# A change to a kernel

A Trainium2 kernel in raw Bass. Each change is traced through the code before it is run; then its result is given, and at the end why.

## The inputs

From the reference program:

~~~python
D_MODEL = 1024
BATCH = 1
SEQ = 512
DEPTH = 4
CHUNK = 64
N_MIXERS = 3
CONV_A_WIDTH = 31
CONV_C_WIDTH = 3
SGU_BLOCK = 128
SGU_HEADS = 8
SGU_WIDTH = 2 * D_MODEL
SGU_GROUP = SGU_WIDTH // SGU_HEADS
D_FF = -(-8 * D_MODEL // (3 * 256)) * 256
D_PLE = 256
ALPHA = (2 * DEPTH) ** 0.25
BETA = (8 * DEPTH) ** -0.25
LN_EPS = 1e-5
N_A = (DEPTH + 2) // 3
N_B = (DEPTH + 1) // 3
N_C = DEPTH // 3
kernel_name = "interleaved_conv_sgu_shortconv_deepnorm_trunk"
_drawn_inputs = setup_inputs
def setup_inputs(seed: int = 0) -> dict:
    key = jax.random.key(seed)
    ks = jax.random.split(key, 32)
    f32 = jnp.float32
    def nrm(k, shape, scale):
        return jax.random.normal(k, shape, f32) * scale
    D, E = D_MODEL, SGU_WIDTH
    return {
        "x": nrm(ks[0], (BATCH, SEQ, D), 1.0),
        "p": nrm(ks[1], (DEPTH, BATCH, SEQ, D_PLE), 1.0),
        "a_w_pw1": nrm(ks[2], (N_A, D, 2 * D), D ** -0.5),
        "a_b_pw1": nrm(ks[3], (N_A, 2 * D), 0.02),
        "a_w_dw": nrm(ks[4], (N_A, CONV_A_WIDTH, D), CONV_A_WIDTH ** -0.5),
        "a_b_dw": nrm(ks[5], (N_A, D), 0.02),
        "a_ln_g": 1.0 + nrm(ks[6], (N_A, D), 0.02),
        "a_ln_b": nrm(ks[7], (N_A, D), 0.02),
        "a_w_pw2": nrm(ks[8], (N_A, D, D), BETA * D ** -0.5),
        "b_w_in": nrm(ks[9], (N_B, D, 2 * E), D ** -0.5),
        "b_b_in": nrm(ks[10], (N_B, 2 * E), 0.02),
        "b_ln_g": 1.0 + nrm(ks[11], (N_B, E), 0.02),
        "b_ln_b": nrm(ks[12], (N_B, E), 0.02),
        "b_w_s": nrm(ks[13], (N_B, SGU_HEADS, SGU_BLOCK, SGU_BLOCK), SGU_BLOCK ** -0.5),
        "b_b_s": 1.0 + nrm(ks[14], (N_B, SGU_HEADS, SGU_BLOCK), 0.02),
        "b_w_out": nrm(ks[15], (N_B, E, D), BETA * E ** -0.5),
        "c_w_in": nrm(ks[16], (N_C, D, 3 * D), D ** -0.5),
        "c_w_conv": nrm(ks[17], (N_C, CONV_C_WIDTH, D), CONV_C_WIDTH ** -0.5),
        "c_w_out": nrm(ks[18], (N_C, D, D), BETA * D ** -0.5),
        "ln1_g": 1.0 + nrm(ks[19], (DEPTH, D), 0.02),
        "ln1_b": nrm(ks[20], (DEPTH, D), 0.02),
        "ln2_g": 1.0 + nrm(ks[21], (DEPTH, D), 0.02),
        "ln2_b": nrm(ks[22], (DEPTH, D), 0.02),
        "ffn_w_gate": nrm(ks[23], (DEPTH, D, D_FF), D ** -0.5),
        "ffn_w_up": nrm(ks[24], (DEPTH, D, D_FF), D ** -0.5),
        "ffn_w_down": nrm(ks[25], (DEPTH, D_FF, D), BETA * D_FF ** -0.5),
        "ple_w_gate": nrm(ks[26], (DEPTH, D, D), D ** -0.5),
        "ple_w_proj": nrm(ks[27], (DEPTH, D_PLE, D), D_PLE ** -0.5),
        "ple_norm_g": 1.0 + nrm(ks[28], (DEPTH, D), 0.02),
    }
def setup_inputs(seed=0):
    import zlib
    import numpy as np
    out = dict(_drawn_inputs(seed))
    spreads = {}
    factors = {'a_b_pw1': 8.0,
     'a_b_dw': 8.0,
     'a_ln_g': 54.896,
     'a_ln_b': 55.532,
     'b_b_in': 8.0,
     'b_ln_g': 64.0,
     'b_ln_b': 64.0,
     'b_b_s': 64.0,
     'ple_norm_g': 3.228,
     'ln1_g': 3.374,
     'ln1_b': 3.429,
     'ln2_g': 3.327,
     'ln2_b': 3.459}
    for name, (base, spread) in spreads.items():
        noise = np.random.default_rng([zlib.crc32(name.encode()), seed]).standard_normal(out[name].shape)
        drawn = base * np.exp(spread * noise) if base else spread * noise
        out[name] = __import__('jax').numpy.asarray(drawn.astype(out[name].dtype))
    for name, factor in factors.items():
        out[name] = (out[name] * factor).astype(out[name].dtype)
    return out
~~~

## The kernel

This version passes the check below. Parts that the changes do not touch are left out, as marked.

~~~python
from contextlib import ExitStack
import concourse.bass as bass
from concourse import mybir
ALU = mybir.AluOpType
ACT = mybir.ActivationFunctionType
F32 = mybir.dt.float32
F32R = mybir.dt.float32r
P = 128
BANK = 512
D_MODEL = 1024
SEQ = 512
DEPTH = 4
CHUNK = 64
X_COLS = 256
# ... lines 15 to 23 stand in the diff
D_FF = 2816
D_PLE = 256
ALPHA = (2 * DEPTH) ** 0.25
EPS = 1e-5
DT = D_MODEL // P
FT = D_FF // P
ET = SGU_WIDTH // P
TT = SEQ // P
PAD = TAPS_A - 1
UK = 2
RING = 6
TILES = 4
LEAD = 4
HALF = SEQ // 2
SKEW = 4
AHEAD = RING - SKEW
class Group:
    def __init__(self, stage, index, g, unit, units, mark):
        self.stage, self.index, self.g, self.unit, self.units, self.mark = stage, index, g, unit, units, mark
        self.tail_g, self.whole = g, None
# ... lines 44 to 47 left out
    def end(self):
        return self.mark + self.units - 1 + TILES
class Stage:
    def __init__(self, kind, layer, k_tiles):
        self.kind, self.layer, self.k_tiles = kind, layer, k_tiles
        self.groups = []
        self.src0 = self.gate0 = self.prod0 = self.norm = self.apply = self.out0 = None
def plan():
    stages, freed = [], {}
    at = {"unit": 0, "g": 0, "mark": 0, "x": DT, "gate": 0, "prod": 0, "halves": 0, "apply": 0, "whole": 0}
    def stage(kind, layer, k_tiles, n_groups, source=DT, skip=None, first=0):
# ... lines 59 to 61 left out
        s.gate0, s.prod0 = at["gate"], at["prod"]
# ... lines 63 to 98 left out
    def write(s, tiles=DT):
        s.out0 = at["x"]
        at["x"] += tiles
    for layer in range(DEPTH):
# ... lines 103 to 129 left out
        stage("ffn_out", layer, FT, 1)
        stage("ple_proj", layer, D_PLE // P, 2)
# ... lines 132 to 147 stand in the diff
    for s in stages:
        by_kind[s.kind, s.layer] = s
    ctx = ExitStack()
    with ctx:
        base = [nc.sbuf_base]
        def sb(name, words, dt=F32):
            at = -(-base[0] // 32) * 32
            base[0] = at + 4 * words
            return nc.alloc_sbuf_tensor_at(name, [P, words], dt, offset=at), at
        def also(name, words, dt, at):
            return nc.alloc_sbuf_tensor_at(name, [P, words], dt, offset=at)
        raw, raw_at = sb("raw", RING * UK * BANK)
        w_lo = also("w_lo", RING * UK * BANK, F32R, raw_at)
        w_hi, _ = sb("w_hi", RING * UK * BANK, F32R)
# ... lines 162 to 174 stand in the diff
        ident, _ = sb("ident", P)
        ones, _ = sb("ones", P)
        ones_r, _ = sb("ones_r", P, F32R)
        small, _ = sb("small", 128)
# ... lines 179 to 183 left out
        def tiles(t, m, n=1, width=SEQ):
            return t[:, m * width:(m + n) * width]
        def tile3(t, m, n, width=SEQ):
            return tiles(t, m, n, width).rearrange("p (n s) -> p n s", n=n)
        def many(ap, n):
            return ap.rearrange("p (o w) -> p o w", o=1).broadcast_to([P, n, ap.shape[1]])
        def bank(g, j, n=1):
            b = (g % 2) * TILES + j
            return psum[:, b * BANK:(b + n) * BANK]
        def banks3(g, j, n):
            return bank(g, j, n).rearrange("p (n s) -> p n s", n=n)
        def hcol(ap, h):
            return ap[:, h * HALF:(h + 1) * HALF]
# ... lines 197 to 221 left out
        def col(name, vec, m=0):
            c = ROW0[name] + vec * DT + m
            return prm[:, c:c + 1]
        HL = FT
        CONV_AT = 8 * SEQ
        CW = PAD + SEQ
        conv_x = h_f32[:, CONV_AT:CONV_AT + DT * CW].rearrange("p (m s) -> p m s", m=DT)
        CONV_Y = HL + 8
        PROJ, PROJ_SQ = DT, 0
        V_BIAS, ROW_SUM, B_S, W_T, W_S = HL + 10, HL + 14, HL + 16, HL + 18, HL + 20
# ... lines 232 to 234 left out
        pt_hi, pt_lo = tiles(a_hi, 4, 2), tiles(a_hi, 6, 2)
        x_in = a_f32[:, 0:TT * D_MODEL]
        v = a_f32[:, 0:TT * SGU_WIDTH].rearrange("p (t e) -> p t e", t=TT)
# ... lines 238 to 263 stand in the diff
            if f < MIX_FIRST:
                return tiles(h_lo, ROW_SUM - HL + f)
            return tiles(h_hi, f - MIX_FIRST) if f < MIX_FIRST + DT else tiles(h_lo, f - MIX_FIRST - DT)
# ... lines 267 to 270 left out
        OUT_PARTS = ((0, 4), (4, 2), (6, 2))
# ... lines 272 to 276 left out
        def out_psum(m0, n, t0=0, n_t=TT):
# ... lines 278 to 287 left out
        def sem(name):
            return ctx.enter_context(nc.semaphore(name))
# ... lines 290 to 292 left out
        pe_done = sem("pe_done")
# ... lines 294 to 296 left out
        prod_ready = sem("prod_ready")
# ... lines 298 to 302 left out
        z_ready = sem("z_ready")
        sq_ready = sem("sq_ready")
        part_summed = sem("part_summed")
# ... lines 306 to 322 left out
        half_affine = sem("half_affine")
        half_lo = sem("half_lo")
        diag_ready = sem("diag_ready")
        taps_hi_ready = sem("taps_hi_ready")
        taps_lo_ready = sem("taps_lo_ready")
        conv_hi_ready = sem("conv_hi_ready")
        conv_lo_ready = sem("conv_lo_ready")
        conv_begun = sem("conv_begun")
# ... lines 331 to 336 stand in the diff
        rms_done = sem("rms_done")
# ... lines 338 to 359 left out
        const_ready = sem("const_ready")
# ... lines 361 to 377 left out
            def add(self, ins_):
                ins_.then_inc(self.s, 1)
                self.n += 1
            def settle(self, back=0):
                if self.n > back:
                    self.eng.wait_ge(self.s, self.n - back)
# ... lines 384 to 407 left out
        def _(sp):
# ... lines 409 to 414 left out
            def parts_of(s, grp, k0):
                rows, whole = slice(k0, k0 + UK), slice(None)
                if s.kind == "ffn_in":
                    both = [ins[name][s.layer].rearrange("(a p) n -> p a n", p=P) for name in ("ffn_w_gate", "ffn_w_up")]
# ... lines 419 to 422 left out
                if len(starts) == 2:
                    return [((whole, whole, slice(256 * i, 256 * (i + 1))), view[:, rows, c:c + 256])
                            for i, c in enumerate(starts)]
                return [((whole, i), view[:, k0 + i, starts[0]:starts[0] + BANK]) for i in range(UK)]
            def load_x(c):
# ... lines 428 to 436 stand in the diff
                    r, end = ROW0[name], ROW0[name] + n * DT
                    while r < end:
                        k = min(end, (r // P + 1) * P) - r
                        sp.dma_start(h_f32[r % P:r % P + k, CONV_Y * SEQ + (r // P) * P:CONV_Y * SEQ + (r // P + 1) * P],
                                     rows[r - ROW0[name]:r - ROW0[name] + k, :]).then_inc(row_landed, 16)
# ... lines 442 to 444 left out
            for s in stages:
                for grp in s.groups:
                    for ku in range(grp.units):
                        if s.kind == "ffn_out" and grp.index == 0 and ku == 9:
                            sp.wait_ge(pe_done, s.groups[0].mark)
                            sp.dma_start(p_raw.rearrange("p (t d) -> p t d", t=TT),
                                         ins["p"][s.layer, 0].rearrange("(t p) d -> p t d", p=P))\
# ... lines 452 to 457 stand in the diff
                        if s.kind == "ple_gate" and s.layer == 0 and grp.index == 1 and ku == 1:
                            sp.wait_ge(pe_done, s.groups[0].mark)
                            sp.dma_start(tiles(h_f32, V_BIAS, 4), ins["b_b_in"][0:1, SGU_WIDTH:2 * SGU_WIDTH]
# ... lines 461 to 465 left out
            for part, (m0, n) in enumerate(OUT_PARTS):
                sp.wait_ge(*((out_copied, part + 1) if part < 2 else (out_last, 2)))
                sp.dma_start(out[0].rearrange("(t p) d -> p t d", p=P)[:, :, m0 * P:(m0 + n) * P], out_sb(m0, n))\
                  .then_inc(out_landed, 16)
            sp.wait_ge(out_landed, 16 * len(OUT_PARTS))
        @block.gpsimd
        def _(pool):
            pool.memset(ident[:, :], 0.0).then_inc(const_ready, 1)
            pool.memset(ones[:, :], 1.0 / D_MODEL).then_inc(const_ready, 1)
# ... lines 475 to 480 stand in the diff
            def turn_x(m):
# ... lines 482 to 484 left out
                for t in range(TT):
                    last = pe.transpose(bank(1, m % TILES)[:, t * P:(t + 1) * P],
# ... lines 487 to 496 left out
            def take_half(g):
                if g >= 2:
                    name, count = freed[g - 2]
                    pe.wait_ge(by_name[name], count)
                elif g == 1:
                    pe.wait_ge(prm_ready, 2)
# ... lines 503 to 564 left out
            def centre(s):
                pe.wait_ge(ysum_ready, s.layer // 3 + 1)
                pe.matmul(bank(s.taps_g + 1, 0), ones_r[:, :], ysum[:, :], start=True, stop=True).then_inc(centre_done, 1)
            def conv_stats(s, h):
                pe.wait_ge(conv_sums, 4 * (s.layer // 3) + 2 * h + 1)
                pe.matmul(hcol(half_bank(s, h, 0), h), ones[:, :], hcol(tiles(tmp, 5), h), start=True, stop=True)\
                    .then_inc(half_stats, 1)
# ... lines 572 to 607 stand in the diff
                    pe.wait_ge(proj_freed, 2 * s.layer + 2)
                pe.matmul(hcol(centre_bank(s, h), 0), ones_r[:, :], hcol(ysum, h),
                          start=True, stop=True).then_inc(y_centred, 1)
            def stats_half(s, h):
                sum_z, sum_sq = hcol(half_bank(s, h, 0), 0), hcol(half_bank(s, h, 1), 0)
# ... lines 613 to 830 left out
        def _(act):
# ... lines 832 to 848 left out
            act.wait_ge(prm_t_done, ROW_TILES)
            act.copy(prm[:, 0:N_ROWS], psum[:, TILES * BANK:TILES * BANK + N_ROWS]).then_inc(prm_ready, 1)
# ... lines 851 to 853 left out
                own.add(act.activation(small[:, 121:122], ones[:, 0:1], ACT.Silu))
# ... lines 855 to 886 stand in the diff
                               bias=col("a_b_dw", c, m), scale=col("a_w_dw", c * TAPS_A + k, m)).then_inc(conv_begun, 1)
            def conv_squares(s):
                c = s.layer // 3
                act.wait_ge(centre_done, c + 1)
# ... lines 891 to 902 stand in the diff
                act.copy(tiles(pt_hi, k), bank(s.groups[0].g + 1, k)).then_inc(pt_hi_ready, 1)
# ... lines 904 to 963 left out
            def conv_norm(s):
                for h in range(2):
# ... lines 966 to 968 left out
                    half_moments(s, h)
                    half_root(s, h)
                    if h == 0:
                        load_silu()
                    for q in range(TILES):
                        half_affine_pair(s, h, q)
            def hi_of(ready, count, out, tile):
                act.wait_ge(ready, count)
                act.copy(out, tile).then_inc(x_hi_ready, 1)
            def ffn_in_epilogue(s, grp):
                hidden = slice(2 * SEQ * grp.index, 2 * SEQ * (grp.index + 1))
                act.wait_ge(pe_done, grp.tile(1))
# ... lines 981 to 986 left out
            def epilogue(s, grp):
# ... lines 988 to 990 left out
                if s.kind == "conv_in":
                    for i in range(2):
                        act.wait_ge(pe_done, grp.tile(2 + i))
                        ins_ = act.activation(tiles(tmp, 2 * (g % 2) + i), bank(g, 2 + i), ACT.Sigmoid,
                                              bias=col("a_b_pw1", 2 * (s.layer // 3) + 1, 2 * grp.index + i))
                        own.add(ins_) if i == 0 else ins_.then_inc(gate_ready, 1)
# ... lines 997 to 1011 stand in the diff
                    act.wait_ge(pe_done, grp.tile(1))
                    act.copy(tiles(tmp, 2 * (g % 2), 2), bank(g, 0, 2)).then_inc(gate_ready, 1)
                if s.kind == "short_gate":
                    act.wait_ge(prod_ready, s.prod0 + grp.index + 1)
                    for m in range(TILES * grp.index, TILES * (grp.index + 1)):
                        act.copy(tiles(a_hi, m), tiles(h_f32, CONV_Y + m)).then_inc(x_hi_ready, 1)
                if s.kind == "sgu_u":
                    for j in range(TILES):
                        f = TILES * grp.index + j
                        act.wait_ge(pe_done, grp.tile(j))
                        ins_ = act.activation(tiles(h_f32, u_tile(f)[0]), bank(g, j), ACT.Gelu_apprx_tanh,
# ... lines 1023 to 1100 left out
            for s in stages:
# ... lines 1102 to 1110 left out
                for grp in s.groups:
                    if s.kind == "conv_in" and grp.index > 0:
                        for u in range(split_end[0], grp.unit + grp.units + LEAD):
# ... lines 1114 to 1125 stand in the diff
            act.copy(out_sb(*OUT_PARTS[1]), out_psum(*OUT_PARTS[1])).then_inc(out_copied, 1)
            act.wait_ge(out_t_done, 3)
            act.copy(out_sb(*OUT_PARTS[2])[:, 0:2], out_psum(*OUT_PARTS[2], 0, 2)).then_inc(out_last, 1)
        @block.vector
        def _(dve):
# ... lines 1131 to 1155 left out
            def three(ap, n):
                return ap.rearrange("p (n s) -> p n s", n=n)
            def norm_centre_sum(z):
                own.settle()
# ... lines 1160 to 1211 stand in the diff
                half_scale(s, 0, 1)
                half_lo_pair(s, 0, 0)
# ... lines 1214 to 1220 stand in the diff
                half_root(s, 1)
                half_scale(s, 1, 0)
                for q in range(1, TILES):
                    half_scale(s, 1, q)
# ... lines 1225 to 1233 stand in the diff
                        dve.wait_ge(enter_done, TILES * (s.layer // 3) + 2 * q + 2)
                    else:
                        dve.wait_ge(pe_done, grp.tile(2 * q + 1))
# ... lines 1237 to 1436 left out
            def proj_out(s, i):
                dve.wait_ge(pe_done, s.groups[i].end())
                dve.tensor_copy(tiles(a_f32, PROJ + TILES * i, 4), bank(s.groups[i].g, 0, 4)).then_inc(proj_freed, 1)
# ... lines 1440 to 1446 stand in the diff
                    for m in (m0, m0 + 1) if k > first or not begun else ():
                        x = conv_x[:, m, PAD - taps + 1 + k:PAD - taps + 1 + k + SEQ]
                        y = tiles(h_f32, CONV_Y + m)
                        w = col(w_name, w0 + k, m)
                        own.settle(back=1)
                        if k == first and fresh and bias is not None:
                            own.add(dve.tensor_scalar(y, x, w, col(bias, s.layer // 3, m), ALU.mult, ALU.add))
                        elif k == first and fresh:
# ... lines 1455 to 1460 stand in the diff
                for i in range(2):
                    m = 2 * grp.index + i
                    ins_ = dve.scalar_tensor_tensor(conv_x[:, m, PAD:PAD + SEQ], bank(grp.g, i),
                                                    col("a_b_pw1", 2 * (s.layer // 3), m), tiles(gate, i),
                                                    ALU.add, ALU.mult)
                    own.add(ins_) if i == 0 else ins_.then_inc(prod_ready, 1)
                dve.wait_ge(prod_ready, s.prod0 + grp.index + 1)
# ... lines 1468 to 1484 left out
            def epilogue(s, grp):
# ... lines 1486 to 1500 left out
                if s.kind == "conv_in":
# ... lines 1502 to 1512 left out
                    if grp.index == 2:
                        gated_input(s, s.groups[2])
                        ahead = s.groups[3].unit + s.groups[3].units + LEAD
# ... lines 1516 to 1520 left out
                        convolve(s, 0, *w, 24, TAPS_A, TAPS_A, "a_b_dw", fresh=False, lo_end_at=ahead)
# ... lines 1522 to 1538 stand in the diff
                    own.settle()
                    y4 = tiles(h_f32, CONV_Y + TILES * grp.index, 4)
                    dve.wait_ge(pe_done, grp.end())
                    dve.tensor_tensor(y4, y4, bank(g, 0, 4), ALU.mult).then_inc(prod_ready, 1)
# ... lines 1543 to 1572 left out
                                                             col("ple_norm_g", s.layer, m), tiles(tmp, j),
# ... lines 1574 to 1653 left out
def kernel(**inputs):
# ... lines 1655 to 1659 left out
    for name in _INS:
        a = _np.ascontiguousarray(inputs[name])
        arrays[f"in_{name}_dram"] = a
        ins[name] = nc.dram_tensor(f"in_{name}_dram", a.shape, mybir.dt.from_np(a.dtype), kind="ExternalInput").ap()
# ... lines 1664 to 1667 left out
~~~

## The check

Each version is built for the chip and then run in the instruction-level simulator with its race detector on. The run must end, and the outputs must be finite and agree with the reference within bounds. A version can fail by a data race, a semaphore race, a deadlock, NaN or inf, wrong values, a read of memory that it has not written, or a refusal by the build. The simulator fills memory that was never written with NaN and refuses most reads of bytes that still belong to an earlier tile. The race detector takes semaphore waits and drains, with what follows from them, as order. Queue order serves between TensorE's matmuls and transposes, except in the row-tile case below; on another engine it does not order a compute instruction's write after an earlier compute instruction's read, whatever the distance. It also counts as data races, when nothing orders them, two engines on one PSUM bank and 32-partition quadrant, reads included; two matmuls from different row tiles of one tiling mode into one bank and quadrant; and two Pool instructions in which different Q7 cores both read or both write the same 16 partitions, the cores being counted from each operand's start partition. A wait on an engine's compute instruction covers its earlier compute instructions. Most reads of SBUF or PSUM bytes last written under another tensor's name are refused, padding included.

## Change 1, to the kernel above

~~~diff
--- before.py
+++ after.py
@@ -15,9 +15,13 @@
 TAPS_A = 31
 TAPS_C = 3
 TAPS_PE = 27
-TAP_PARTS = ((0, 14), (14, TAPS_PE))
-TAPS_LAST = 10
-DIAGS_A_UNIT = 3
+LAST_PARTS = ((0, 9), (9, 18), (18, TAPS_PE))
+TAPS_LAST = 15
+CENTRE_AT = 6
+K_SHARED = 12
+PHASED = ((4, 0), (5, 0), (3, K_SHARED), (6, 0))
+TILE_ROWS = P // 2
+DIAGS_A_UNIT = 6
 SGU_BLOCK = 128
 SGU_HEADS = 8
 SGU_WIDTH = 2 * D_MODEL
@@ -132,16 +136,16 @@
         norm_halves(stage("ffn_out", layer, FT, 1, first=1))
         write(stage("ple_gate", layer, DT, 2))
     return stages, at, freed
-ROWS = [("ln1_g", DEPTH), ("ln1_b", DEPTH), ("ln2_g", DEPTH), ("ln2_b", DEPTH), ("ple_norm_g", DEPTH),
+ROW_LIST = [("ln1_g", DEPTH), ("ln1_b", DEPTH), ("ln2_g", DEPTH), ("ln2_b", DEPTH), ("ple_norm_g", DEPTH),
         ("a_b_pw1", 4), ("a_b_dw", 2), ("a_ln_g", 2), ("a_ln_b", 2),
         ("b_b_in", 4), ("b_ln_g", 2), ("b_ln_b", 2), ("a_w_dw", 2 * TAPS_A), ("c_w_conv", TAPS_C)]
 ROW0 = {}
 N_ROWS = 0
-for _name, _n in ROWS:
+for _name, _n in ROW_LIST:
     ROW0[_name] = N_ROWS
     N_ROWS += _n * DT
 ROW_TILES = -(-N_ROWS // P)
-N_ROW_DMAS = sum((ROW0[_name] + _n * DT - 1) // P - ROW0[_name] // P + 1 for _name, _n in ROWS)
+N_ROW_DMAS = sum((ROW0[_name] + _n * DT - 1) // P - ROW0[_name] // P + 1 for _name, _n in ROW_LIST)
 def trunk(nc, ins, out):
     stages, totals, freed = plan()
     by_kind = {}
@@ -162,13 +166,16 @@
         xf, _ = sb("xf", DT * SEQ)
         a_hi, a_at = sb("a_hi", DT * SEQ, F32R)
         a_lo, _ = sb("a_lo", DT * SEQ, F32R)
+        sb("a_end", TILE_ROWS)
         a_f32 = also("a_f32", 2 * DT * SEQ, F32, a_at)
+        a_blocks = also("a_blocks", 2 * DT * SEQ + TILE_ROWS, F32R, a_at)
         h_hi, h_at = sb("h_hi", FT * SEQ, F32R)
         h_lo, _ = sb("h_lo", FT * SEQ, F32R)
         h_f32 = also("h_f32", 2 * FT * SEQ, F32, h_at)
         tmp, _ = sb("tmp", 6 * SEQ)
-        mean, _ = sb("mean", SEQ)
+        mean, mean_at = sb("mean", SEQ)
         var, _ = sb("var", SEQ)
+        mean_var = also("mean_var", 2 * SEQ, F32R, mean_at)
         rstd, rstd_at = sb("rstd", SEQ)
         ysum = also("ysum", SEQ, F32R, rstd_at)
         prm, _ = sb("prm", ROW_TILES * P)
@@ -238,26 +245,57 @@
         SPLIT_LOW = CONV_AT + DT * CW
         SPLIT_HIGH = (CONV_Y + DT) * SEQ
         N_LOW = (HL * SEQ - SPLIT_LOW) // CW
-        TAPS_AT = SPLIT_HIGH + (2 * TILES - N_LOW) * CW - HL * SEQ
-        assert TAPS_AT + 2 * TAPS_A * DT <= HL * SEQ and 2 * TAPS_PE <= 2 * DT * SEQ // P
+        N_SPLIT = 2 * len(PHASED) + 1
+        TAPS_AT = SPLIT_HIGH + (N_SPLIT - N_LOW) * CW - HL * SEQ
+        assert TAPS_AT + 2 * TAPS_A * DT <= HL * SEQ and 2 * TAPS_PE <= 2 * DT * SEQ // P and CW <= 2 * SEQ
+        SPLIT_TILES = [m for m, _ in PHASED] + [DT - 1]
         def conv_split(i, part):
-            at, slot = 0, 2 * i + part
+            slot = 2 * i + part - 1
+            if slot < 0:
+                return mean_var[:, 0:CW]
             if slot < N_LOW:
                 at = SPLIT_LOW + slot * CW
                 return h_hi[:, at:at + CW]
             at = SPLIT_HIGH - HL * SEQ + (slot - N_LOW) * CW
             return h_lo[:, at:at + CW]
+        def by_phase(ap):
+            return ap.rearrange("p (v q) -> p q v", q=2)
+        def phased(ap):
+            return ap.rearrange("p (q v) -> p q v", q=2)
+        rep = prm[:, ROW_TILES * P - TILE_ROWS:ROW_TILES * P]
+        assert N_ROWS + TILE_ROWS <= ROW_TILES * P
+        def block_at(n, k, part):
+            if n < 2:
+                at = (2 * n + part) * (TAPS_A + 1) * TILE_ROWS
+                t = a_blocks
+            else:
+                at = (TAPS_A + 1) * TILE_ROWS if n == 2 else 0
+                t = (h_hi, h_lo)[part]
+            at += (TAPS_A - k) * TILE_ROWS
+            return t, at
+        def tap_block(n, k, part):
+            t, at = block_at(n, k, part)
+            return t[:, at:at + TILE_ROWS]
+        def block_pair(n, e, part, r):
+            t, at = block_at(n, e, part)
+            return t[r * TILE_ROWS:(r + 1) * TILE_ROWS, at:at + P]
+        def phase_part(n):
+            return (PHASED[n][1] + TAPS_A) // 2
+        def phase_bank(s, n, r):
+            return bank(s.taps_g, 2 * (n % 2) + r)
+        def turned(n):
+            return tiles(tmp, n % 2), tiles(tmp, 2 + n % 2)
         def prm_taps(s):
             c = ROW0["a_w_dw"] + s.layer // 3 * TAPS_A * DT
             return prm[:, c:c + TAPS_A * DT]
         taps_hi = h_lo[:, TAPS_AT:TAPS_AT + TAPS_A * DT]
         taps_lo = h_f32[:, HL * SEQ + TAPS_AT + TAPS_A * DT:HL * SEQ + TAPS_AT + 2 * TAPS_A * DT]
-        def diag(i, k, part):
+        def diag(k, part):
             n, per = 2 * k + part, DT * SEQ // P
-            t = ((a_hi, a_lo), (h_hi, h_lo))[i % 2][n // per]
+            t = (a_hi, a_lo)[n // per]
             return t[:, n % per * P:(n % per + 1) * P]
-        def taps_bank(s, i, h):
-            return bank(s.taps_g, i) if i < 3 or h == 0 else bank(s.taps_g + 1, 1)
+        def taps_bank(s, h):
+            return bank(s.taps_g, 0) if h == 0 else bank(s.taps_g + 1, 1)
         MIX_FIRST = TILES
         MIX_SPLITS = (2 * TILES - 1, 3 * TILES - 1)
         def uf_hi(f):
@@ -331,6 +369,9 @@
         conv_sums = sem("conv_sums")
         enter_done = sem("enter_done")
         taps_done = sem("taps_done")
+        phase_out = sem("phase_out")
+        phase_turned = [sem(f"phase_turned{n}") for n in range(len(PHASED))]
+        phase_placed = sem("phase_placed")
         proj_sq = sem("proj_sq")
         proj_freed = sem("proj_freed")
         rms_sums = sem("rms_sums")
@@ -428,9 +469,17 @@
                 sp.dma_start(x_in.rearrange("p (t d) -> p t d", t=TT)[:, :, c * X_COLS:(c + 1) * X_COLS],
                              ins["x"][0].rearrange("(t p) d -> p t d", p=P)[:, :, c * X_COLS:(c + 1) * X_COLS])\
                   .then_inc(x_landed[c], 16)
+            def turn_phases(s, n):
+                made, whole = turned(n)
+                sp.wait_ge(phase_out, len(PHASED) * (s.layer // 3) + n + 1)
+                for q in range(2):
+                    for r in range(2):
+                        sp.dma_start(whole[r * TILE_ROWS:(r + 1) * TILE_ROWS, q * HALF:(q + 1) * HALF],
+                                     made[q * TILE_ROWS:(q + 1) * TILE_ROWS, r * HALF:(r + 1) * HALF])\
+                          .then_inc(phase_turned[n], 16)
             def load_rows():
                 n_dma = 0
-                for name, n in ROWS:
+                for name, n in ROW_LIST:
                     ap = ins[name]
                     ap = ap.rearrange("a b n -> (a b n)") if len(ap.shape) == 3 else ap.rearrange("a n -> (a n)")
                     rows = ap.rearrange("(r c) -> r c", c=P)
@@ -452,6 +501,9 @@
                               .then_inc(p_landed, 16)
                         if grp.unit + ku < len(x_landed):
                             load_x(grp.unit + ku)
+                        if s.kind == "mixer_out" and s.layer % 3 == 0 and grp.index == 1 and ku == AHEAD:
+                            for n in range(len(PHASED)):
+                                turn_phases(s, n)
                         load(grp.unit + ku, parts_of(s, grp, ku * UK))
                         if grp.unit + ku == RING - 1:
                             load_rows()
@@ -475,6 +527,13 @@
             pool.wait_ge(const_ready, 1)
             pool.affine_select(out=ident[:, :], in_=ident[:, :], compare_op=ALU.not_equal, fill=1.0,
                                base=0, pattern=[[-1, P]], channel_multiplier=1).then_inc(const_ready, 1)
+            pool.memset(rep, 0.0).then_inc(const_ready, 1)
+            pool.wait_ge(const_ready, 4)
+            for r in range(2):
+                pool.affine_select(out=rep, in_=rep, compare_op=ALU.not_equal, fill=1.0,
+                                   base=-r * TILE_ROWS, pattern=[[-1, TILE_ROWS]], channel_multiplier=1)\
+                    .then_inc(const_ready, 1)
+                pool.wait_ge(const_ready, 5 + r)
         @block.tensor
         def _(pe):
             pe.wait_ge(const_ready, 3)
@@ -572,36 +631,49 @@
                 pe.wait_ge(conv_sums, 4 * (s.layer // 3) + 2 * h + 2)
                 pe.matmul(hcol(half_bank(s, h, 1), h), ones[:, :], hcol(tiles(tmp, 4), h), start=True, stop=True)\
                     .then_inc(half_stats, 1)
-            def tap(s, i, k, o, x0, n):
-                x_hi, x_lo = (conv_split(i, part)[:, x0 + k:x0 + k + n] for part in range(2))
-                pe.matmul(o, diag(i, k, 0), x_lo, start=(k == 0), stop=False)
-                pe.matmul(o, diag(i, k, 1), x_hi, start=False, stop=False)
-                return pe.matmul(o, diag(i, k, 0), x_hi, start=False, stop=(k == TAPS_PE - 1))
+            def phase_tap(s, n, e):
+                at = e % 2 * (CW // 2) + e // 2
+                for w, x in ((0, 1), (1, 0), (0, 0)):
+                    for r in range(2):
+                        moving = conv_split(n, x)[r * TILE_ROWS:(r + 1) * TILE_ROWS, at:at + HALF]
+                        last = pe.matmul(phase_bank(s, n, r)[:, 0:HALF], block_pair(n, e, w, r), moving,
+                                         start=(e == PHASED[n][1] and (w, x) == (0, 1)),
+                                         stop=(e == TAPS_A and (w, x) == (0, 0)))
+                return last
+            def last_tap(k, o, h):
+                x_hi, x_lo = (conv_split(len(PHASED), part)[:, h * HALF + k:h * HALF + k + HALF] for part in range(2))
+                pe.matmul(o, diag(k, 0), x_lo, start=(k == 0), stop=False)
+                pe.matmul(o, diag(k, 1), x_hi, start=False, stop=False)
+                return pe.matmul(o, diag(k, 0), x_hi, start=False, stop=(k == TAPS_PE - 1))
             def conv_taps(s):
-                c = s.layer // 3
+                c, n_diags = s.layer // 3, 2 * len(PHASED) + len(LAST_PARTS)
                 pe.wait_ge(pe_done, s.groups[-1].end())
-                for i in range(TILES):
-                    pe.wait_ge(conv_lo_ready, TILES * c + i + 1)
-                    for h in range(2 if i == TILES - 1 else 1):
-                        o = taps_bank(s, i, h) if i < TILES - 1 else hcol(taps_bank(s, i, h), h)
-                        if i == TILES - 1 and h == 1:
-                            o = hcol(taps_bank(s, i, h), 1)
-                        if h == 0 and i == 0:
-                            take_half(s.taps_g)
-                        if h == 1:
-                            take_half(s.taps_g + 1)
-                        for part, (k0, k1) in enumerate(TAP_PARTS):
-                            if h == 0:
-                                pe.wait_ge(diag_ready, 2 * (TILES * c + i) + part + 1)
-                            for k in range(k0, k1):
-                                last = tap(s, i, k, o, h * HALF, HALF if i == TILES - 1 else SEQ)
-                                if h == 1 and k == TAPS_LAST:
-                                    conv_stats(s, 0)
-                            if i < TILES - 1 or part == 1:
-                                last.then_inc(taps_done, 1)
-                            if i == TILES - 2 and part == 1:
+                take_half(s.taps_g)
+                for n, (m, k0) in enumerate(PHASED):
+                    pe.wait_ge(conv_lo_ready, len(SPLIT_TILES) * c + n + 1)
+                    if n >= 2:
+                        pe.wait_ge(phase_out, len(PHASED) * c + n - 1)
+                    pe.wait_ge(diag_ready, n_diags * c + 2 * n + 1)
+                    for e in range(k0, TAPS_A + 1):
+                        if e == phase_part(n):
+                            pe.wait_ge(diag_ready, n_diags * c + 2 * n + 2)
+                        last = phase_tap(s, n, e)
+                    last.then_inc(taps_done, 1)
+                pe.wait_ge(conv_lo_ready, len(SPLIT_TILES) * (c + 1))
+                pe.wait_ge(phase_out, len(PHASED) * c + len(PHASED) - 1)
+                for h in range(2):
+                    o = hcol(taps_bank(s, h), h)
+                    for part, (k0, k1) in enumerate(LAST_PARTS):
+                        if h == 0:
+                            pe.wait_ge(diag_ready, n_diags * c + 2 * len(PHASED) + part + 1)
+                        for k in range(k0, k1):
+                            last = last_tap(k, o, h)
+                            if h == 0 and k == CENTRE_AT:
                                 take_half(s.taps_g + 1)
                                 centre(s)
+                            if h == 1 and k == TAPS_LAST:
+                                conv_stats(s, 0)
+                    last.then_inc(taps_done, 1)
             def centre_half(s, h):
                 pe.wait_ge(y_ready, 2 * s.norm + h + 1)
                 if s.kind == "ffn_out" and h == 0:
@@ -855,32 +927,48 @@
             def load_sqrt():
                 own.settle()
                 own.add(act.activation(small[:, 120:121], ones[:, 0:1], ACT.Sqrt))
-            def diag_pair(s, i, k):
-                c = s.layer // 3
-                act.activation(diag(i, k, 0), ident[:, :], ACT.Copy, scale=col("a_w_dw", c * TAPS_A + k, TILES + i))
-                return act.activation(diag(i, k, 1), ident[:, :], ACT.Copy,
-                                      scale=taps_lo[:, k * DT + TILES + i:k * DT + TILES + i + 1])
+            def no_block(t, at):
+                act.activation(t[:, at:at + TILE_ROWS], rep, ACT.Copy, scale=0.0)
+            def block_tap(s, n, k):
+                c, (m, k0) = s.layer // 3, PHASED[n]
+                act.activation(tap_block(n, k, 0), rep, ACT.Copy, scale=col("a_w_dw", c * TAPS_A + k, m))
+                ins_ = act.activation(tap_block(n, k, 1), rep, ACT.Copy, scale=taps_lo[:, k * DT + m:k * DT + m + 1])
+                if k + 1 in (phase_part(n), TAPS_A):
+                    ins_.then_inc(diag_ready, 1)
             def split_with_diags(s, u):
                 split_to(u + 1)
-                n = u - s.groups[2].unit
-                if n == 0:
+                i = u - s.groups[2].unit
+                if i == 0:
                     act.wait_ge(taps_lo_ready, s.layer // 3 + 1)
-                for k in range(DIAGS_A_UNIT * n, min(DIAGS_A_UNIT * (n + 1), TAPS_PE)):
-                    ins_ = diag_pair(s, 0, k)
-                    if k + 1 in (TAP_PARTS[0][1], TAPS_PE):
-                        ins_.then_inc(diag_ready, 1)
-            def conv_diag(s, i):
-                c = s.layer // 3
-                if i == 1:
-                    act.wait_ge(pe_done, s.groups[-1].end())
-                for part, (k0, k1) in enumerate(TAP_PARTS):
-                    if i >= 2:
-                        act.wait_ge(taps_done, 8 * c + 2 * (i - 2) + part + 1)
-                    for k in range(k0, k1):
-                        ins_ = diag_pair(s, i, k)
-                    ins_.then_inc(diag_ready, 1)
+                    act.wait_ge(const_ready, 6)
+                    for z in range(5):
+                        no_block(a_blocks, z * (TAPS_A + 1) * TILE_ROWS)
+                for j in range(DIAGS_A_UNIT * i, min(DIAGS_A_UNIT * (i + 1), 2 * TAPS_A)):
+                    block_tap(s, j // TAPS_A, j % TAPS_A)
+            def more_blocks(s, n, k0, k1):
+                for k in range(k0, k1):
+                    block_tap(s, n, k)
+            def last_diags(s, part):
+                c, m = s.layer // 3, DT - 1
+                for k in range(*LAST_PARTS[part]):
+                    act.activation(diag(k, 0), ident[:, :], ACT.Copy, scale=col("a_w_dw", c * TAPS_A + k, m))
+                    ins_ = act.activation(diag(k, 1), ident[:, :], ACT.Copy, scale=taps_lo[:, k * DT + m:k * DT + m + 1])
+                ins_.then_inc(diag_ready, 1)
             def conv_hi(s, i):
-                act.copy(conv_split(i, 0), conv_x[:, TILES + i, :]).then_inc(conv_hi_ready, 1)
+                x = conv_x[:, SPLIT_TILES[i], :]
+                if i < len(PHASED):
+                    act.copy(phased(conv_split(i, 0)), by_phase(x)).then_inc(conv_hi_ready, 1)
+                else:
+                    act.copy(conv_split(i, 0), x).then_inc(conv_hi_ready, 1)
+            def phase_evict(s, n):
+                act.wait_ge(taps_done, (len(PHASED) + 2) * (s.layer // 3) + n + 1)
+                both = bank(s.taps_g, 2 * (n % 2), 2).rearrange("p (r v) -> p r v", r=2)[:, :, 0:HALF]
+                act.copy(turned(n)[0].rearrange("p (r v) -> p r v", r=2), both).then_inc(phase_out, 1)
+            def phase_place(s, n):
+                m = PHASED[n][0]
+                act.wait_ge(phase_turned[n], 64 * (s.layer // 3 + 1))
+                act.activation(by_phase(tiles(h_f32, CONV_Y + m)), phased(turned(n)[1]), ACT.Identity,
+                               bias=col("a_b_dw", s.layer // 3, m)).then_inc(phase_placed, 1)
             def conv_begin(s, m, k):
                 c = s.layer // 3
                 act.activation(tiles(h_f32, CONV_Y + m), conv_x[:, m, k:k + SEQ], ACT.Identity,
@@ -891,12 +979,13 @@
                 act.activation(mean[:, :], bank(s.taps_g + 1, 0), ACT.Copy, scale=2.0).then_inc(centre_saved, 1)
                 act.wait_ge(z_ready, 6 * c + 1)
                 act.activation(tiles(tmp, 0, 4), tiles(h_f32, CONV_Y, 4), ACT.Square).then_inc(sq_ready, 1)
+                act.wait_ge(z_ready, 6 * c + 4)
+                act.activation(tiles(h_f32, 0, TILES - 1), tiles(h_f32, CONV_Y + TILES, TILES - 1), ACT.Square)\
+                    .then_inc(sq_ready, 1)
+            def conv_last_square(s, h):
+                c = s.layer // 3
                 act.wait_ge(part_summed, c + 1)
-                for j in range(TILES - 1):
-                    act.wait_ge(z_ready, 6 * c + 2 + j)
-                    act.activation(tiles(tmp, j), tiles(h_f32, CONV_Y + TILES + j), ACT.Square).then_inc(sq_ready, 1)
-            def conv_last_square(s, h):
-                act.wait_ge(z_ready, 6 * (s.layer // 3) + 5 + h)
+                act.wait_ge(z_ready, 6 * c + 5 + h)
                 act.activation(hcol(tiles(tmp, 3), h), hcol(tiles(h_f32, CONV_Y + DT - 1), h), ACT.Square).then_inc(sq_ready, 1)
             def embed(s, k):
                 act.wait_ge(pt_done, 2 * s.layer + k + 1)
@@ -997,15 +1086,29 @@
                     if grp.index == 0:
                         act.copy(taps_hi, prm_taps(s)).then_inc(taps_hi_ready, 1)
                     if grp.index == 3:
-                        conv_diag(s, 1)
+                        act.wait_ge(pe_done, s.groups[-1].end())
+                        for t in (h_hi, h_lo):
+                            for z in range(2):
+                                no_block(t, z * (TAPS_A + 1) * TILE_ROWS)
+                            no_block(t, (2 * TAPS_A + 2 - K_SHARED) * TILE_ROWS)
+                        more_blocks(s, 2, K_SHARED, TAPS_A)
+                        act.wait_ge(prod_ready, s.prod0 + 4)
+                        conv_hi(s, 3)
+                        conv_hi(s, 4)
+                        conv_begin(s, DT - 1, TAPS_PE)
                         split_more(AHEAD)
-                        act.wait_ge(prod_ready, s.prod0 + 4)
-                        conv_hi(s, 2)
-                        conv_hi(s, 3)
-                        conv_begin(s, 6, TAPS_PE)
-                        conv_begin(s, 7, TAPS_PE)
-                        conv_diag(s, 2)
-                        conv_diag(s, 3)
+                        phase_evict(s, 0)
+                        more_blocks(s, 3, 0, phase_part(3))
+                        phase_evict(s, 1)
+                        phase_place(s, 0)
+                        more_blocks(s, 3, phase_part(3), TAPS_A)
+                        phase_evict(s, 2)
+                        for part in range(len(LAST_PARTS)):
+                            last_diags(s, part)
+                            if part == 0:
+                                phase_place(s, 1)
+                        phase_evict(s, 3)
+                        phase_place(s, 3)
                         conv_squares(s)
                         conv_norm(s)
                 if s.kind == "short_in":
@@ -1114,12 +1217,10 @@
                             split_with_diags(s, u)
                             if u == s.groups[3].unit + s.groups[3].units + 1:
                                 act.wait_ge(prod_ready, s.prod0 + 3)
-                                conv_hi(s, 0)
-                                conv_hi(s, 1)
+                                for i in range(3):
+                                    conv_hi(s, i)
                                 conv_begin(s, 2, 0)
                                 conv_begin(s, 3, 0)
-                                conv_begin(s, 4, TAPS_PE)
-                                conv_begin(s, 5, TAPS_PE)
                     split_to(grp.unit + grp.units + LEAD)
                     epilogue(s, grp)
             act.wait_ge(out_t_done, 2)
@@ -1160,52 +1261,52 @@
                 own.add(dve.tensor_tensor(tiles(tmp, 4, 2), z(0, 2), z(2, 2), ALU.add))
                 own.settle()
                 dve.tensor_tensor(ysum[:, :], tiles(tmp, 4), tiles(tmp, 5), ALU.add).then_inc(ysum_ready, 1)
-            def conv_sum(total, part, *waits):
-                for ready, count in waits:
-                    dve.wait_ge(ready, count)
-                own.settle(back=1)
-                own.add(dve.tensor_tensor(total, total, part, ALU.add))
-            def conv_evict(s, i, h=None):
-                z, o = tiles(h_f32, CONV_Y + TILES + i), taps_bank(s, i, h or 0)
-                part = (lambda ap: ap) if h is None else (lambda ap: hcol(ap, h))
-                dve.wait_ge(taps_done, 8 * (s.layer // 3) + (2 * i + 2 if h is None else 7 + h))
-                dve.tensor_tensor(part(z), part(o), part(z), ALU.add).then_inc(z_ready, 1)
+            def conv_evict(s, h):
+                z, o = tiles(h_f32, CONV_Y + DT - 1), taps_bank(s, h)
+                dve.wait_ge(taps_done, (len(PHASED) + 2) * (s.layer // 3) + len(PHASED) + 1 + h)
+                dve.tensor_tensor(hcol(z, h), hcol(o, h), hcol(z, h), ALU.add).then_inc(z_ready, 1)
+            def phase_add(s, n):
+                dve.wait_ge(phase_turned[n], 64 * (s.layer // 3 + 1))
+                own.settle()
+                y = by_phase(tiles(h_f32, CONV_Y + PHASED[n][0]))
+                own.add(dve.tensor_tensor(y, y, phased(turned(n)[1]), ALU.add))
             def conv_sums_of(s):
                 c = s.layer // 3
                 y = lambda m, n: tiles(h_f32, CONV_Y + m, n)
-                sum_z, sum_sq = tiles(tmp, 5), tiles(tmp, 4)
+                sum_z, sum_sq, both = tiles(tmp, 5), tiles(tmp, 4), tiles(tmp, 4, 2)
                 dve.wait_ge(centre_saved, c + 1)
                 dve.tensor_tensor(three(y(0, 4), 4), three(y(0, 4), 4), many(mean[:, :], 4), ALU.subtract).then_inc(z_ready, 1)
                 own.settle()
-                own.add(dve.tensor_tensor(three(y(4, 4), 4), three(y(4, 4), 4), many(mean[:, :], 4), ALU.subtract))
-                own.settle()
+                dve.wait_ge(phase_placed, (len(PHASED) - 1) * (c + 1))
+                dve.tensor_tensor(three(y(4, 4), 4), three(y(4, 4), 4), many(mean[:, :], 4), ALU.subtract).then_inc(z_ready, 3)
                 dve.wait_ge(z_ready, 6 * c + 1)
-                own.add(dve.tensor_tensor(tiles(tmp, 4, 2), y(0, 2), y(2, 2), ALU.add))
-                dve.wait_ge(taps_done, 8 * c + 4)
-                dve.tensor_tensor(y(TILES, 2), bank(s.taps_g, 0, 2), y(TILES, 2), ALU.add).then_inc(z_ready, 2)
-                own.settle()
+                own.add(dve.tensor_tensor(both, y(0, 2), y(2, 2), ALU.add))
+                dve.wait_ge(sq_ready, 4 * c + 1)
+                own.add(dve.tensor_tensor(tiles(tmp, 0, 2), tiles(tmp, 0, 2), tiles(tmp, 2, 2), ALU.add))
+                dve.wait_ge(z_ready, 6 * c + 4)
+                own.settle(back=1)
+                own.add(dve.tensor_tensor(both, both, y(4, 2), ALU.add))
+                dve.wait_ge(sq_ready, 4 * c + 2)
+                own.settle(back=1)
+                own.add(dve.tensor_tensor(tiles(tmp, 0, 2), tiles(tmp, 0, 2), tiles(h_f32, 0, 2), ALU.add))
+                own.settle(back=1)
                 own.add(dve.tensor_tensor(sum_z, sum_sq, sum_z, ALU.add))
-                dve.wait_ge(sq_ready, 6 * c + 1)
-                own.add(dve.tensor_tensor(tiles(tmp, 0, 2), tiles(tmp, 0, 2), tiles(tmp, 2, 2), ALU.add))
-                own.settle()
-                dve.tensor_tensor(sum_sq, tiles(tmp, 0), tiles(tmp, 1), ALU.add).then_inc(part_summed, 1)
+                own.settle()
+                own.add(dve.tensor_tensor(sum_sq, tiles(tmp, 0), tiles(tmp, 1), ALU.add))
+                own.add(dve.tensor_tensor(sum_z, sum_z, y(6, 1), ALU.add))
+                own.settle(back=1)
+                dve.tensor_tensor(sum_sq, sum_sq, tiles(h_f32, 2), ALU.add).then_inc(part_summed, 1)
                 dve.wait_ge(part_summed, c + 1)
-                for i in range(2):
-                    conv_sum(sum_z, y(TILES + i, 1), (z_ready, 6 * c + 2 + i))
-                    conv_sum(sum_sq, tiles(tmp, i), (sq_ready, 6 * c + 2 + i))
-                conv_evict(s, 2)
-                conv_sum(sum_z, y(TILES + 2, 1), (z_ready, 6 * c + 4))
-                conv_sum(sum_sq, tiles(tmp, 2), (sq_ready, 6 * c + 4))
             def conv_last_sums(s, h):
                 c = s.layer // 3
                 sum_z, sum_sq = hcol(tiles(tmp, 5), h), hcol(tiles(tmp, 4), h)
                 own.settle()
                 dve.wait_ge(z_ready, 6 * c + 5 + h)
                 dve.tensor_tensor(sum_z, sum_z, hcol(tiles(h_f32, CONV_Y + DT - 1), h), ALU.add).then_inc(conv_sums, 1)
-                dve.wait_ge(sq_ready, 6 * c + 5 + h)
+                dve.wait_ge(sq_ready, 4 * c + 3 + h)
                 dve.tensor_tensor(sum_sq, sum_sq, hcol(tiles(tmp, 3), h), ALU.add).then_inc(conv_sums, 1)
             def conv_norm(s):
-                conv_evict(s, 3, 0)
+                conv_evict(s, 0)
                 conv_last_sums(s, 0)
                 half_root(s, 0)
                 half_scale(s, 0, 0)
@@ -1214,7 +1315,7 @@
                 half_scale(s, 0, 2)
                 half_lo_pair(s, 0, 1)
                 half_scale(s, 0, 3)
-                conv_evict(s, 3, 1)
+                conv_evict(s, 1)
                 half_lo_pair(s, 0, 2)
                 conv_last_sums(s, 1)
                 half_lo_pair(s, 0, 3)
@@ -1225,9 +1326,11 @@
                     half_lo_pair(s, 1, q - 1)
                 half_lo_pair(s, 1, 3)
             def conv_lo(s, i):
-                dve.wait_ge(conv_hi_ready, TILES * (s.layer // 3) + i + 1)
-                dve.tensor_tensor(conv_split(i, 1), conv_x[:, TILES + i, :], conv_split(i, 0).bitcast(F32), ALU.subtract)\
-                   .then_inc(conv_lo_ready, 1)
+                dve.wait_ge(conv_hi_ready, len(SPLIT_TILES) * (s.layer // 3) + i + 1)
+                lo, x, hi = conv_split(i, 1), conv_x[:, SPLIT_TILES[i], :], conv_split(i, 0).bitcast(F32)
+                if i < len(PHASED):
+                    lo, x, hi = phased(lo), by_phase(x), phased(hi)
+                dve.tensor_tensor(lo, x, hi, ALU.subtract).then_inc(conv_lo_ready, 1)
             def enter_half(s, grp, h):
                 for q in range(2):
                     if h == 0:
@@ -1440,7 +1543,7 @@
             def convolve(s, m0, w_name, w0, first, end, taps, bias, fresh=True, lo_end_at=0):
                 begun = s.kind == "conv_in" and m0 > 0 and fresh
                 if begun:
-                    dve.wait_ge(conv_begun, 6 * (s.layer // 3) + m0)
+                    dve.wait_ge(conv_begun, 3 * (s.layer // 3) + 2)
                 for k in range(first, end):
                     if k > first and (k - first) % 3 == 0:
                         lo_to(min(lo_end[0] + 1, lo_end_at))
@@ -1455,6 +1558,19 @@
                             own.add(dve.tensor_scalar(y, x, w, None, ALU.mult))
                         else:
                             own.add(dve.scalar_tensor_tensor(y, x, w, y, ALU.mult, ALU.add))
+            def tap_alone(s, m, k, y, fresh=False):
+                x, w = conv_x[:, m, k:k + SEQ], col("a_w_dw", s.layer // 3 * TAPS_A + k, m)
+                if fresh:
+                    own.add(dve.tensor_scalar(y, x, w, None, ALU.mult))
+                else:
+                    own.add(dve.scalar_tensor_tensor(y, x, w, y, ALU.mult, ALU.add))
+            def convolve_alone(s, m, first, end):
+                sums = tiles(h_f32, CONV_Y + m), tiles(tmp, 5)
+                for k in range(first, end):
+                    own.settle(back=1)
+                    tap_alone(s, m, k, sums[(k - first) % 2], fresh=(k == first + 1))
+                own.settle()
+                own.add(dve.tensor_tensor(sums[0], sums[0], sums[1], ALU.add))
             def gated_input(s, grp):
                 gate = tiles(tmp, 2 * (grp.g % 2), 2)
                 dve.wait_ge(gate_ready, s.gate0 + grp.index + 1)
@@ -1522,17 +1638,20 @@
                         own.settle()
                         convolve(s, 2, *w, 0, 4, TAPS_A, "a_b_dw", lo_end_at=ahead)
                         gated_input(s, s.groups[3])
-                        convolve(s, 2, *w, 4, 20, TAPS_A, "a_b_dw", fresh=False, lo_end_at=ahead)
                         conv_lo(s, 2)
+                        convolve(s, 2, *w, 4, K_SHARED, TAPS_A, "a_b_dw", fresh=False, lo_end_at=ahead)
                         conv_lo(s, 3)
+                        conv_lo(s, 4)
                         lo_to(ahead)
                         lo_more(AHEAD)
-                        convolve(s, 2, *w, 20, TAPS_A, TAPS_A, "a_b_dw", fresh=False)
+                        convolve_alone(s, 2, K_SHARED, TAPS_A)
+                        phase_add(s, 2)
                         norm_centre_sum(y)
                     if grp.index == 3:
-                        own.settle()
-                        for m in (4, 6):
-                            convolve(s, m, *w, TAPS_PE, TAPS_A, TAPS_A, "a_b_dw")
+                        dve.wait_ge(conv_begun, 3 * (s.layer // 3 + 1))
+                        for k in range(TAPS_PE + 1, TAPS_A):
+                            own.settle()
+                            tap_alone(s, DT - 1, k, tiles(h_f32, CONV_Y + DT - 1))
                         conv_sums_of(s)
                         conv_norm(s)
                 if s.kind == "short_gate":
~~~

### Trace

1. Hunks in order.
- Constants: `LAST_PARTS`, `TAPS_LAST` 10→15, `CENTRE_AT`, `PHASED`, `DIAGS_A_UNIT` 6.
- `ROWS` is renamed.
- SBUF: `a_end` (64 words), and the views `a_blocks` and `mean_var`.
- Layout: nine split slots with the first in `mean_var`, `rep` in the tail of `prm`, and tap blocks in `a_blocks`/`h_hi`/`h_lo`. `diag(k, part)` now lies always in `a_hi`/`a_lo`.
- Semaphores: `phase_out`, `phase_turned[n]`, `phase_placed`.
- SP: `turn_phases` (four DMAs each). Pool: builds `rep`.
- PE: row-tiled `phase_tap` on banks 0..3 of `taps_g`, then `last_tap` for tile 7.
- ACT: blocks, evictions, placement, and squares in `h_f32` tiles 0..2.
- DVE: `phase_add`, new sums, `convolve_alone`, `tap_alone`.

2. Do the layouts fit? CW=542, SPLIT_LOW=4096+4336=8432, and N_LOW=2832//542=5. N_SPLIT=9 and TAPS_AT=19456+4·542−11264=10360; adding 496 gives 10856 ≤ 11264. Slots run −1..8. N_ROWS=103·8=824, so `rep` starts at 832 and the copy `prm[:, 0:N_ROWS]` misses it.
SBUF named in print comes to 49152+16384+32768+256+90112+12288+6144+3584+1536+512 = 212736 bytes, against about 208 KiB. It fits only narrowly, if the base leaves that room and lines 179-183 add none; those are left out.

3. Is `rep` right and ordered? The select value is p−c−64r, giving ones at p=c and p=c+64. Pool increments 4, 5, 6 with waits between, and ACT has `act.wait_ge(const_ready, 6)`. On the printed lines only Pool increments it.

4. Is the phase arithmetic right? Pair e is tap e followed by tap e−1. For n=0, e=31 begins on zero block 0 and e=0 ends on zero block 32·64. The fifth zero, at 8192, is `a_end`. For n=2, e=12 needs tap 11 to be zero: 32·64+20·64=52·64, which is `(2 * TAPS_A + 2 - K_SHARED)`. Moving offset at e=31 is 271+15=286, and +256 ends at 542. The output is (q, channel) by v in bank r, and the DMAs turn it into channel by (q, v). Values agree.

5. Do the row tiles clash? r=0 writes bank 0 or 2, r=1 bank 1 or 3. n=2 waits `phase_out` 4c+1, n=3 waits 4c+2, and the final taps wait 4c+3, after eviction of n=2. No bank is shared between row tiles, and each reuse has a semaphore.

6. Counts. `diag_ready`: 4·2+3=11 per layer, equal to `n_diags`. `taps_done`: 4+2=6, and `conv_evict` waits 6c+5+h. `conv_lo_ready` 5, `z_ready` 1+3+2=6, `sq_ready` 1+1+2=4, `phase_placed` 3. Blocks: 62 at six a unit need 11 units, and groups 2 and 3 plus LEAD give 12. All match.

7. Deadlock through SP? It stops at mixer_out unit 6. ACT has already split LEAD+AHEAD=6 units (0..5), all loaded. Evicting n=3 needs blocks written after `phase_place(s, 0)`, which needs only turn 0. DVE `phase_add(s, 2)` needs turn 2. PE `centre` sits after the phase taps. No cycle appears.

8. Are the `tmp` tiles reused safely? Evict 2 rewrites tmp 0 after place 0 waited for turn 0. DMA 2 writes tmp 2 after `phase_out` 4c+3, which follows ACT's place 0. Evict 3 and DMA 3 mirror this with place 1. The squares over tmp 0..3 wait for `z_ready` 6c+1, which follows DVE's `phase_add`. Each DMA set is awaited at its full 64, which the Trainium skill's DMA page requires to know the data landed.

9. DVE arithmetic. `convolve_alone` k=12 goes to y, 13 to tmp 5 and 14 to y, with `settle(back=1)` covering the op two back. Tile 7: PE takes taps 0..26, ACT 27 with bias, DVE 28..30. `conv_sums_of` sums tiles 0..6 with settles between dependent adds. Squares in `h_f32` 0..2 overwrite n=3's blocks only after evict 3. Nothing wrong here.

10. What overwrites the last diagonals while PE reads them? Before, i=3 used `(h_hi, h_lo)`; now `t = (a_hi, a_lo)[n // per]` with n=2k+part and per=32. So k=0..15 lie in `a_hi` and k=16..26 in `a_lo`, words 0..2815. PE reads these for h=0 and again for h=1. The stats of half 0 go out in h=1 after k=15, so taps 16..26 of h=1 still come after them, reading `a_lo`.

11. Does the norm of half 0 write there? DVE `conv_norm` runs `half_scale(s, 0, 1)`, `half_lo_pair(s, 0, 0)`, `half_scale(s, 0, 2)`, `half_lo_pair(s, 0, 1)`, and only then `conv_evict(s, 1)`, the wait on the final `taps_done`. The body of `half_lo_pair` is left out.
Could its target be h? In the passing version tile 7's diagonals lay in `h_hi` and `h_lo` through half 1, with half 0's normalisation issued after tap 10. Low parts in `h_lo` tiles 0..3 would have met the reads of k≥16 there. The short mixer also feeds its output product from `tiles(a_hi, m)`. The printed lines therefore point to `a_hi`/`a_lo` as the target.

12. With that target, pair 0 writes `a_lo` tiles 0 and 1, half 0: words 0..255 and 512..767. These hold diagonals n=32,33 and 36,37, that is k=16 and k=18. Pair 1 writes words 1024.., n=40 onward, k=20 and up. The chain behind the write is `half_stats` (after k=15), root, scale, affine, lo; none waits for k=16..26. PE and DVE are separate queues, so nothing orders this write after the reads. The high parts in `a_hi` are safe, since k≤15 precedes the stats. `conv_evict(s, 1)` comes too late for pairs 0 and 1.

13. Weighing: counts, values, banks and DMA turns hold. The unordered write of `a_lo` over tile 7's diagonals is the fault found, resting on an inferred target. The tight space sum is a lesser doubt. The forecast is a data race in the first conv layer between DVE low-part writes and PE reads of `diag` for k≥16.

Verdict before the run: it fails with a data race (chance of passing: 39 in 100).

### Result

The version failed with a data race.

~~~text
RaceCondition: Single-core race (core 0)
WRITE(a_lo_54) without proper synchronization with prior op READ(a_lo_54) which is PE instruction #1254, but this WRITE is only synchronized with PE instructions through #1251.
Prior Instruction I-2792 :  PE Matmult out=[dt.float32@psum_set+2816:[[4096, 128], [1, 256]]] in=[dt.float32r@h_lo_59_set+9548:[[11264, 128], [1, 256]], dt.float32r@a_lo_54_set:[[4096, 128], [1, 128]]] start_tensor_calc=False stop_tensor_calc=False tile_size=(128, 128) tile_position=(0, 0) 
Current Instruction I-20336 : DVE TensorTensor wait:S[half_affine]>=2 out=[dt.float32r@a_lo_54_set:[[4096, 128], [512, 2], [1, 256]]] in=[dt.float32@h_f32_60_set+15360:[[22528, 128], [512, 2], [1, 256]], dt.float32@a_hi_53_set:[[4096, 128], [512, 2], [1, 256]]] op=AluOpType.subtract  update:S[half_lo]++1
~~~

## Trying a fix

Step 12 found it: PE #1254 is tap 16's third matmul in `h == 1`, one tap beyond #1251, the second `conv_stats` matmul. DVE I-20336 writes only columns 0..255 of each `SEQ` tile, so taps 16..26 need the other halves; the early stats can then stay.

~~~diff
--- before.py
+++ after.py
@@ -292,7 +292,8 @@
         taps_lo = h_f32[:, HL * SEQ + TAPS_AT + TAPS_A * DT:HL * SEQ + TAPS_AT + 2 * TAPS_A * DT]
         def diag(k, part):
-            n, per = 2 * k + part, DT * SEQ // P
-            t = (a_hi, a_lo)[n // per]
-            return t[:, n % per * P:(n % per + 1) * P]
+            late, n = divmod(2 * k + part, 4 * DT)
+            t, n = divmod(n, 2 * DT)
+            at = n // 2 * SEQ + late * HALF + n % 2 * P
+            return (a_hi, a_lo)[t][:, at:at + P]
         def taps_bank(s, h):
             return bank(s.taps_g, 0) if h == 0 else bank(s.taps_g + 1, 1)
~~~

Taps 0..15 fill exactly 32 blocks in the first halves of `a_hi` and `a_lo`, all read before `conv_stats(s, 0)`. Taps 16..26 use 22 of 32 blocks in the second halves, which half 1's normalisation should reach only after its own stats. Every diagonal follows `phase_evict(s, 2)`, so the tap blocks are free. No count or size changes. The remaining risk is a left-out full-width write, or a second fault in the sums or layer 3. Chance of passing: 81 in 100.

The patched version passed the check.

The run passed, so no full-width write or second fault appears in it; the patched version was not run on a chip. The patch cures the fault: taps 16..26 leave the halves that half 0's normalisation writes, with no wait added and the early statistics kept. It gives up only the contiguous packing, and the layout now depends on `TAPS_LAST` being at least 11. "each `SEQ` tile" holds for the two `a_lo` tiles that this write names. No other place needs mending on the printed lines.

## Why change 1 failed

The deciding rule is in the check: a write on one engine after a read on another needs a semaphore, or what follows from one, as order. The Trainium skill's architecture page calls unsynchronised access to the same memory a real hazard. Before the change tile 7's diagonals lay in `(h_hi, h_lo)`, away from this write. A chip could read overwritten weights; not run.

The trace in hindsight. The forecast was right. Steps 10 to 12 decided it, and the message confirms tap 16 and the write of pair 0; it names neither tap 18 nor pair 1. Step 1 miscounts the layout: five tiles of two parts make ten split buffers, one in `mean_var` and nine (slots 0 to 8) in `h_hi` and `h_lo`, as step 2's "Slots run −1..8" has it; nothing in the forecast rests on it. Step 11 inferred the target of `half_lo_pair` from the old placement and from `tiles(a_hi, m)`, because its body is left out; the message settles it as `a_lo`. Step 12's unseen wait chain is settled by "only synchronized with PE instructions through #1251". Step 2's doubt, the narrow room with lines left out, is settled by the build and by the patched version, which keeps the same SBUF allocations.

To carry over. When scratch operands such as diagonals move into a buffer that a later stage writes, list the reads still to come after the semaphore that starts that stage, and check that each write waits for every one of them whose bytes it touches.
